# Two-layer transformer trunk with retention, stick-breaking attention and SwiGLU

A Trainium2 kernel in Tile, and a series of changes to it. Each change is traced through the code, then its result is given.

The residual stream is kept feature-major in eight resident `x` tiles of 128 by 512, and each of the two layers runs `mixer` and then `ffn`. Weight units arrive by DMA in `raw` and are split on ScalarE and VectorE into float32r high and low parts, so that `mm3` or `mm3_swapped` forms each weight product from three TensorE matmuls into a PSUM bank. Stick-breaking attention is cut into steps by `ORDER`, and each call of `beside` runs the next piece, while one is left, between the projections and the retention work. Working tiles share tags: 37 buffers in `slots`, 17 in `low` and four banks each in `psg` and `psa`. A tile takes its buffer at its first write, in code order within a tag, and gives it back after its last reader, while semaphores between engines are generated from the recorded accesses.

## The reference

~~~python
import jax, jax.numpy as jnp
from jax import lax
import numpy as np
D_MODEL = 1024
BATCH = 1
SEQ = 512
DEPTH = 2
RET_HEADS = 4
RET_DK = 128
RET_DV = 256
RET_QK = RET_HEADS * RET_DK
RET_V = RET_HEADS * RET_DV
RET_CHUNK = 128
ROPE_BASE = 10000.0
SB_HEADS = 8
SB_DH = 64
SB_W = SB_HEADS * SB_DH
SB_BLOCK = 128
FF = ((8 * D_MODEL + 3 * 256 - 1) // (3 * 256)) * 256
NORM_EPS = 1e-6
IN_SPLITS = (RET_QK, RET_QK, RET_V, RET_V, SB_W, SB_W, SB_W, D_MODEL, D_MODEL)
IN_COLS = sum(IN_SPLITS)
kernel_name = "hybrid_retention_stickbreaking_gated"
def _rmsnorm(x, g):
    x32 = x.astype(jnp.float32)
    y = x32 * lax.rsqrt(jnp.mean(x32 * x32, axis=-1, keepdims=True) + NORM_EPS)
    return (y * g.astype(jnp.float32)).astype(x.dtype)
def _split_cols(p):
    offs = np.cumsum(IN_SPLITS)[:-1].tolist()
    return jnp.split(p, offs, axis=-1)
def _rope(x):
    S, d = x.shape[1], x.shape[-1]
    half = d // 2
    pos = jnp.arange(S, dtype=jnp.float32)
    inv = 1.0 / (ROPE_BASE ** (jnp.arange(half, dtype=jnp.float32) / half))
    ang = pos[:, None] * inv[None, :]
    cos = jnp.cos(ang)[None, :, None, :]
    sin = jnp.sin(ang)[None, :, None, :]
    x32 = x.astype(jnp.float32)
    x1, x2 = x32[..., :half], x32[..., half:]
    return jnp.concatenate([x1 * cos - x2 * sin, x1 * sin + x2 * cos], axis=-1)
def _retention_chunkwise(q, k, v):
    B, S, H, DK = q.shape
    DV = v.shape[-1]
    C = RET_CHUNK
    N = S // C
    log_g = jnp.log1p(-jnp.exp2(-5.0 - jnp.arange(H, dtype=jnp.float32)))
    q = q.reshape(B, N, C, H, DK)
    k = k.reshape(B, N, C, H, DK)
    v = v.reshape(B, N, C, H, DV)
    i = jnp.arange(C, dtype=jnp.float32)
    diff = i[:, None] - i[None, :]
    dec = jnp.where(diff[None] >= 0,
                    jnp.exp(log_g[:, None, None] * jnp.maximum(diff, 0.0)[None]), 0.0)
    scores = jnp.einsum('bnihd,bnjhd->bnhij', q, k) * dec[None, None]
    o_intra = jnp.einsum('bnhij,bnjhe->bnihe', scores, v)
    k_dec = jnp.exp(log_g[:, None] * (C - 1.0 - i)[None, :])
    kv = jnp.einsum('bnjhd,hj,bnjhe->nbhde', k, k_dec, v)
    chunk_dec = jnp.exp(log_g * C)[None, :, None, None]
    def step(R, kv_n):
        return chunk_dec * R + kv_n, R
    _, R_prev = lax.scan(step, jnp.zeros((B, H, DK, DV), jnp.float32), kv)
    q_dec = jnp.exp(log_g[:, None] * (i + 1.0)[None, :])
    o_cross = jnp.einsum('bnihd,nbhde,hi->bnihe', q, R_prev, q_dec)
    return (o_intra + o_cross).reshape(B, S, H, DV)
def _head_norm(y):
    mu = jnp.mean(y, axis=-1, keepdims=True)
    var = jnp.mean(jnp.square(y - mu), axis=-1, keepdims=True)
    return (y - mu) * lax.rsqrt(var + NORM_EPS)
def _stick_breaking(q, k, v):
    B, S, H, d = q.shape
    scale = d ** -0.5
    outs = []
    for blk in range(S // SB_BLOCK):
        start, end = blk * SB_BLOCK, (blk + 1) * SB_BLOCK
        qb = q[:, start:end]
        kk = k[:, :end]
        vv = v[:, :end]
        z = jnp.einsum('bqhd,bkhd->bhqk', qb, kk).astype(jnp.float32) * scale
        q_pos = start + jnp.arange(SB_BLOCK)
        k_pos = jnp.arange(end)
        mask = (k_pos[None, :] < q_pos[:, None])[None, None]
        log_beta = jax.nn.log_sigmoid(z)
        log_one_minus = jnp.where(mask, jax.nn.log_sigmoid(-z), 0.0)
        suffix = lax.cumsum(log_one_minus, axis=3, reverse=True) - log_one_minus
        A = jnp.where(mask, jnp.exp(log_beta + suffix), 0.0)
        outs.append(jnp.einsum('bhqk,bkhd->bqhd', A.astype(v.dtype), vv))
    return jnp.concatenate(outs, axis=1)
def _mixer(h, w_in, w_ret_o, w_sb_o, w_out):
    B, S, _ = h.shape
    proj = jnp.einsum('bsd,df->bsf', h, w_in)
    rq, rk, rv, rg, sq, sk, sv, gr, gs = _split_cols(proj)
    rq = _rope(rq.reshape(B, S, RET_HEADS, RET_DK))
    rk = _rope(rk.reshape(B, S, RET_HEADS, RET_DK)) * (RET_DK ** -0.5)
    rv = rv.reshape(B, S, RET_HEADS, RET_DV).astype(jnp.float32)
    ret = _head_norm(_retention_chunkwise(rq, rk, rv)).reshape(B, S, RET_V).astype(h.dtype)
    ret = ret * jax.nn.silu(rg)
    ret = jnp.einsum('bsv,vd->bsd', ret, w_ret_o)
    sb = _stick_breaking(sq.reshape(B, S, SB_HEADS, SB_DH),
                         sk.reshape(B, S, SB_HEADS, SB_DH),
                         sv.reshape(B, S, SB_HEADS, SB_DH)).reshape(B, S, SB_W)
    sb = jnp.einsum('bsv,vd->bsd', sb, w_sb_o)
    merged = jax.nn.sigmoid(gr) * ret + jax.nn.sigmoid(gs) * sb
    return jnp.einsum('bsd,de->bse', merged, w_out)
def _swiglu(h, w_gate_up, w_down):
    gu = jnp.einsum('bsd,df->bsf', h, w_gate_up)
    g, u = gu[..., :FF], gu[..., FF:]
    return jnp.einsum('bsf,fd->bsd', jax.nn.silu(g) * u, w_down)
def setup_inputs(seed: int = 0) -> dict:
    key = jax.random.key(seed)
    ks = jax.random.split(key, 10)
    f32 = jnp.float32
    def w(k, shape, fan_in):
        return jax.random.normal(k, shape, f32) * (fan_in ** -0.5)
    return {
        "x": jax.random.normal(ks[0], (BATCH, SEQ, D_MODEL), f32),
        "norm_mix": 1.0 + 0.02 * jax.random.normal(ks[1], (DEPTH, D_MODEL), f32),
        "w_in": w(ks[2], (DEPTH, D_MODEL, IN_COLS), D_MODEL),
        "w_ret_o": w(ks[3], (DEPTH, RET_V, D_MODEL), RET_V),
        "w_sb_o": w(ks[4], (DEPTH, SB_W, D_MODEL), SB_W),
        "w_out": w(ks[5], (DEPTH, D_MODEL, D_MODEL), D_MODEL),
        "norm_ffn": 1.0 + 0.02 * jax.random.normal(ks[6], (DEPTH, D_MODEL), f32),
        "w_gate_up": w(ks[7], (DEPTH, D_MODEL, 2 * FF), D_MODEL),
        "w_down": w(ks[8], (DEPTH, FF, D_MODEL), FF),
        "norm_final": 1.0 + 0.02 * jax.random.normal(ks[9], (D_MODEL,), f32),
    }
def reference(x, norm_mix, w_in, w_ret_o, w_sb_o, w_out, norm_ffn, w_gate_up, w_down, norm_final):
    h = x
    for layer in range(DEPTH):
        hn = _rmsnorm(h, norm_mix[layer])
        h = h + _mixer(hn, w_in[layer], w_ret_o[layer], w_sb_o[layer], w_out[layer])
        hn = _rmsnorm(h, norm_ffn[layer])
        h = h + _swiglu(hn, w_gate_up[layer], w_down[layer])
    return _rmsnorm(h, norm_final)
_drawn_inputs = setup_inputs
def setup_inputs(seed=0):
    import zlib
    import numpy as np
    out = dict(_drawn_inputs(seed))
    spreads = {}
    factors = {'norm_ffn': 2.759, 'norm_final': 2.853}
    for name, (base, spread) in spreads.items():
        noise = np.random.default_rng([zlib.crc32(name.encode()), seed]).standard_normal(out[name].shape)
        drawn = base * np.exp(spread * noise) if base else spread * noise
        out[name] = __import__('jax').numpy.asarray(drawn.astype(out[name].dtype))
    for name, factor in factors.items():
        out[name] = (out[name] * factor).astype(out[name].dtype)
    return out
~~~

## The kernel

This version passes the check below.

~~~python
from contextlib import ExitStack
import numpy as np
import concourse.bass as bass
import concourse.tile as tile
from concourse import mybir
from concourse._compat import with_exitstack
F32 = mybir.dt.float32
F32R = mybir.dt.float32r
I32 = mybir.dt.int32
BF16 = mybir.dt.bfloat16
AF = mybir.ActivationFunctionType
ALU = mybir.AluOpType
P = 128
D = 1024
T = 512
L = 2
KC = D // P
NT = T // P
RH, DK, DV = 4, 128, 256
SH, SD = 8, 64
FF = 2816
NF = FF // P
EPS = 1e-6
NEG = -1e30
ORDER = "S0 A0 B0 C0 S1 T0 A1 V0+B1 C1 S2 T1 A2 V1+B2 C2 S3 T2 A3 V2+B3 C3 -0 T3 V3"
DOWN = [(0, 8), (8, 15), (15, 22)]
class Trunk:
    def __init__(self, ctx, tc):
        self.tc, self.nc = tc, tc.nc
        pool = lambda name, bufs, **k: ctx.enter_context(tc.tile_pool(name=name, bufs=bufs, **k))
        self.const = pool("const", 1)
        self.xgp = pool("xgp", 1)
        self.wp = pool("wp", 3)
        self.low = pool("low", 17)
        self.rawp = pool("rawp", 3)
        self.res = pool("res", 1)
        self.sm = pool("sm", 2)
        self.slots = pool("slots", 37)
        self.psg = pool("psg", 4, space=bass.MemoryType.PSUM)
        self.psa = pool("psa", 4, space=bass.MemoryType.PSUM)
    def unit(self, src, n=1024):
        nc = self.nc
        raw = self.rawp.tile([P, 1024], F32, name="raw", tag="raw")
        with self.tc.issue_after(self.last_load):
            nc.sync.dma_start(out=raw[:, :n], in_=src)
        hi = self.wp.tile([P, 1024], F32R, name="whi", tag="whi")
        nc.scalar.activation(hi[:, :n], raw[:, :n], AF.Copy)
        lo = self.wp.tile([P, 1024], F32R, name="wlo", tag="wlo")
        nc.vector.tensor_tensor(out=lo[:, :n], in0=raw[:, :n], in1=hi[:, :n], op=ALU.subtract)
        return hi, lo
    def slot(self, name, dt=F32, low=False):
        return (self.low if low else self.slots).tile([P, T], dt, name=name, tag="low" if low else "slot")
    def bank(self):
        return self.psg.tile([P, T], F32, name="g", tag="g")
    def abank(self):
        return self.psa.tile([P, T], F32, name="a", tag="a")
    def mm3(self, out, ah, al, bh, bl, start, stop):
        mm = self.nc.tensor.matmul
        mm(out, lhsT=ah, rhs=bh, start=start, stop=False)
        mm(out, lhsT=ah, rhs=bl, start=False, stop=False)
        mm(out, lhsT=al, rhs=bh, start=False, stop=stop)
    def feature_tile(self, src, xs, ps=None, first=True, last=True, off=0):
        n = len(xs)
        hi, lo = self.unit(src, n * P) if not isinstance(src, tuple) else src
        if ps is None:
            ps = self.bank()
        for c, (xh, xl) in enumerate(xs):
            s = slice(off + c * P, off + (c + 1) * P)
            self.mm3(ps, hi[:, s], lo[:, s], xh, xl, first and c == 0, last and c == n - 1)
        return ps
    def token_tiles(self, srcs, xs, beside):
        ps = [self.bank() for _ in range(NT)]
        for u, src in enumerate(srcs):
            hi, lo = self.unit(src)
            for t in range(NT):
                for c in range(2):
                    xh, xl = xs[2 * u + c]
                    ts, s = slice(t * P, (t + 1) * P), slice(c * T, (c + 1) * T)
                    first, last = u == 0 and c == 0, u == KC // 2 - 1 and c == 1
                    self.mm3_swapped(ps[t], xh[:, ts], xl[:, ts], hi[:, s], lo[:, s], first, last)
            if u < len(srcs) - 1:
                beside()
        return ps
    def mm3_swapped(self, out, ah, al, bh, bl, start, stop):
        mm = self.nc.tensor.matmul
        mm(out, lhsT=ah, rhs=bh, start=start, stop=False)
        mm(out, lhsT=al, rhs=bh, start=False, stop=False)
        mm(out, lhsT=ah, rhs=bl, start=False, stop=stop)
    def rsqrt(self, v, new, on_act=False):
        nc = self.nc
        a, y = new("rs_a"), new("rs_y")
        yi = y.bitcast(I32)
        nc.vector.tensor_single_scalar(out=yi, in_=v.bitcast(I32), scalar=1, op=ALU.logical_shift_right)
        nc.vector.tensor_scalar(out=yi, in0=yi, scalar1=-1, scalar2=0x5F3759DF, op0=ALU.mult, op1=ALU.add)
        for _ in range(3):
            if on_act:
                nc.scalar.activation(a, y, AF.Square)
            else:
                nc.vector.tensor_tensor(out=a, in0=y, in1=y, op=ALU.mult)
            nc.vector.scalar_tensor_tensor(out=a, in0=a, scalar=-0.5, in1=v, op0=ALU.mult, op1=ALU.mult)
            nc.vector.scalar_tensor_tensor(out=y, in0=a, scalar=1.5, in1=y, op0=ALU.add, op1=ALU.mult)
        return y
    def rms_rows(self, acc, width, on_act=True):
        ps = self.abank()
        for i, part in enumerate(self.split(acc, "acc")):
            self.nc.tensor.matmul(ps, lhsT=self.onesr, rhs=part, start=i == 0, stop=i == 1)
        v = self.slot("rs_v")
        self.nc.vector.tensor_scalar(out=v, in0=ps, scalar1=1.0 / width, scalar2=EPS, op0=ALU.mult, op1=ALU.add)
        return self.rsqrt(v, self.slot, on_act)
    def rms_tokens(self, accs, width, ts=range(NT)):
        n = len(ts)
        ps = self.bank()
        for j, t in enumerate(ts):
            for i, acc in enumerate(accs):
                self.nc.tensor.matmul(ps[:, j : j + 1], lhsT=acc[:, t * P : (t + 1) * P], rhs=self.ones[:, 0:1], start=i == 0, stop=i == len(accs) - 1)
        v = self.sm.tile([P, NT], F32, name="rs_v", tag="rs_v")[:, :n]
        self.nc.vector.tensor_scalar(out=v, in0=ps[:, :n], scalar1=1.0 / width, scalar2=EPS, op0=ALU.mult, op1=ALU.add)
        return self.rsqrt(v, lambda name: self.sm.tile([P, NT], F32, name=name, tag=name)[:, :n])
    def start_norm(self, which):
        self.norm_col = which
        self.acc = None
        self.xs = []
    def feed(self, c, square=True):
        nc, x, g = self.nc, self.x[c], self.norms[:, self.norm_col * KC + c : self.norm_col * KC + c + 1]
        xh = self.xgp.tile([P, T], F32R, name=f"xh{c}", tag=f"xh{c}")
        nc.scalar.activation(xh, x, AF.Copy, scale=g)
        xl = self.xgp.tile([P, T], F32R, name=f"xl{c}", tag=f"xl{c}")
        nc.vector.scalar_tensor_tensor(out=xl, in0=x, scalar=g, in1=xh, op0=ALU.mult, op1=ALU.subtract)
        self.xs.append((xh, xl))
        if square:
            self.square(c)
    def load_start(self, xT, norms, wf):
        nc = self.nc
        self.first = {}
        self.tc.keep_in_program_order(nc.scalar.preload_act_table_set("natural_log_exp_and_others"))
        def load(t, src):
            self.last_load = self.tc.keep_in_program_order(nc.sync.dma_start(out=t, in_=src)).ins
        def half(i, k):
            raw, hi, lo = self.slot("raw"), self.slot("whi", F32R), self.slot("wlo", F32R)
            load(raw, wf[8 + i][:, k * T : (k + 1) * T])
            nc.scalar.activation(hi, raw, AF.Copy)
            nc.vector.tensor_tensor(out=lo, in0=raw, in1=hi, op=ALU.subtract)
            self.first[i, k] = hi, lo
        self.start_norm(0)
        nc.scalar.dma_start(out=self.norms, in_=norms)
        for c in range(KC):
            load(self.x[c], xT[c * P : (c + 1) * P, :])
            self.feed(c, square=False)
            if c % 4 == 0:
                half(0, c // 4)
                half(1, c // 4)
            elif c % 4 == 1:
                half(2, c // 4)
                half(3, c // 4)
        for c in range(KC):
            self.square(c)
    def first_tiles(self):
        ps = [self.bank() for _ in range(4)]
        for c, (xh, xl) in enumerate(self.xs):
            for i in range(4):
                hi, lo = self.first[i, c // 4]
                s = slice(c % 4 * P, (c % 4 + 1) * P)
                self.mm3(ps[i], hi[:, s], lo[:, s], xh, xl, c == 0, c == KC - 1)
            if c == 4:
                rb = self.rms_rows(self.acc, D, on_act=False)
        return ps, rb
    def square(self, c):
        nc, x = self.nc, self.x[c]
        if self.acc is None:
            self.acc = self.sm.tile([P, T], F32, name="acc", tag="acc", bufs=1)
            nc.scalar.activation(self.acc, x, AF.Square)
        else:
            sq = self.sm.tile([P, T], F32, name="sq", tag="sq", bufs=2)
            nc.scalar.activation(sq, x, AF.Square)
            nc.gpsimd.tensor_tensor(out=self.acc, in0=self.acc, in1=sq, op=ALU.add)
    def split(self, src, name, low=False):
        nc = self.nc
        h, l = self.slot(name + "_h", F32R, low), self.slot(name + "_l", F32R, low)
        nc.scalar.activation(h, src, AF.Copy)
        nc.vector.tensor_tensor(out=l, in0=src, in1=h, op=ALU.subtract)
        return h, l
    def mixer(self, wf, wt, wsb, wro, wout, tabs, dec):
        nc, xs, slot = self.nc, self.xs, self.slot
        if self.first:
            first, rb = self.first_tiles()
        else:
            first = [self.feature_tile(wf[8], xs)]
            rb = self.rms_rows(self.acc, D)
        def scaled(u, name):
            ps = self.feature_tile(wf[u], xs)
            t = slot(name)
            nc.vector.tensor_tensor(out=t, in0=ps, in1=rb, op=ALU.mult)
            return t
        s_q, s_k = [], []
        for i in range(4):
            ps = first[i] if i < len(first) else self.feature_tile(wf[8 + i], xs)
            t = slot("sq")
            if self.first:
                nc.scalar.activation(t, ps, AF.Copy)
                ps = t
            nc.vector.scalar_tensor_tensor(out=t, in0=ps, scalar=SD**-0.5, in1=rb, op0=ALU.mult, op1=ALU.mult)
            s_q.append(t)
        self.first = None
        for i in range(4):
            s_k.append(scaled(12 + i, "sk"))
        s_v = []
        cosr, sinr = slot("cosr"), slot("sinr")
        for i, t in enumerate((cosr, sinr)):
            nc.scalar.dma_start(out=t, in_=tabs[i])
            nc.vector.tensor_tensor(out=t, in0=t, in1=rb, op=ALU.mult)
        qk = {}
        def rope(which, pr):
            u = which * 4 + pr * 2
            a = self.feature_tile(wf[u], xs)
            beside()
            b = self.feature_tile(wf[u + 1], xs)
            t = [slot("rt") for _ in range(4)]
            for ti, (s, tab) in zip(t, ((a, cosr), (b, sinr), (a, sinr), (b, cosr))):
                nc.vector.tensor_tensor(out=ti, in0=s, in1=tab, op=ALU.mult)
            for j in range(2):
                dst, s = slot("qk"), slice(64 * j, 64 * j + 64)
                nc.vector.tensor_tensor(out=dst[0:64, :], in0=t[0][s, :], in1=t[1][s, :], op=ALU.subtract)
                nc.vector.tensor_tensor(out=dst[64:128, :], in0=t[2][s, :], in1=t[3][s, :], op=ALU.add)
                qk[which, 2 * pr + j] = dst
            beside()
        vc = {}
        def values(half):
            ps = self.token_tiles([wt[half * 4 + i] for i in range(4)], xs, beside)
            for t in range(NT):
                v, (h, l) = slot("v"), (slot("vc_h", F32R, True), slot("vc_l", F32R, True))
                vc[t, half] = h, l
                for j in range(2):
                    c = slice(j * DV, (j + 1) * DV)
                    s = self.sm.tile([P, 1], F32, name="vs", tag="vs")
                    nc.scalar.activation(v[:, c], ps[t][:, c], AF.Copy, scale=ytok[:, t : t + 1], accum_out=s)
                    m = self.sm.tile([P, 1], F32, name="vm", tag="vm")
                    nc.vector.tensor_single_scalar(out=m, in_=s, scalar=-1.0 / DV, op=ALU.mult)
                    nc.scalar.activation(h[:, c], v[:, c], AF.Identity, bias=m)
                    nc.vector.scalar_tensor_tensor(out=l[:, c], in0=v[:, c], scalar=m, in1=h[:, c], op0=ALU.add, op1=ALU.subtract)
        sbx = []
        if self.norm_col:
            self.tc.keep_in_program_order(nc.scalar.preload_act_table_set("natural_log_exp_and_others"))
        ops = {}
        def stacked(pr):
            q, k = s_q[pr], s_k[pr]
            ops[pr] = []
            for j in range(2):
                m, o = slice(64 * j, 64 * j + 64), slice(64 - 64 * j, 128 - 64 * j)
                qq, kk, kl = slot("qq", F32R), slot("kk", F32R), slot("kl", F32R)
                nc.scalar.activation(kk[m, :], k[m, :], AF.Copy)
                nc.scalar.activation(qq[m, :], q[m, :], AF.Copy)
                nc.vector.tensor_tensor(out=qq[o, :], in0=q[m, :], in1=qq[m, :], op=ALU.subtract)
                nc.scalar.activation(kk[o, :], k[m, :], AF.Copy)
                for r in (m, o):
                    nc.vector.tensor_tensor(out=kl[r, :], in0=k[m, :], in1=kk[m, :], op=ALU.subtract)
                ops[pr].append((qq, kk, kl))
        at, cx = {}, {}
        def stick_weights(pr, kind):
            for j in range(2):
                parts = {"A": [(3, 0)], "B": [(2, 0)], "C": [(1, 0), (0, 256)]}[kind]
                n = T if kind == "A" else T - P
                zb = self.abank()
                z = zb[:, :n]
                qq, kk, kl = ops[pr][j]
                for i, o in parts:
                    w, qs = (i + 1) * P, slice(i * P, (i + 1) * P)
                    u = max(w, 2 * P)
                    nc.tensor.matmul(zb[:, o : o + u], lhsT=qq[:, qs], rhs=kk[:, :u], start=True, stop=False, skip_group_check=True)
                    nc.tensor.matmul(zb[:, o : o + u], lhsT=qq[:, qs], rhs=kl[:, :u], start=False, stop=False, skip_group_check=True)
                    nc.tensor.matmul(z[:, o + w - P : o + w], lhsT=self.identb, rhs=self.maskb, start=False, stop=True, skip_group_check=True)
                    cx[pr, j, i] = (kind, j, o)
                w, s = slot("w")[:, :n], slot("z")[:, :n]
                nc.scalar.activation(w, z, AF.Abs)
                nc.scalar.activation(w, w, AF.Exp, scale=-1.0)
                nc.scalar.activation(w, w, AF.Ln, bias=1.0)
                nc.vector.scalar_tensor_tensor(out=w, in0=z, scalar=0.0, in1=w, op0=ALU.max, op1=ALU.add)
                keep = self.keep[kind == "C"][:, :n]
                nc.vector.tensor_tensor_scan(out=s[:, ::-1], data0=keep[:, ::-1], data1=w[:, ::-1], initial=0.0, op0=ALU.mult, op1=ALU.subtract)
                nc.vector.tensor_tensor(out=s, in0=z, in1=s, op=ALU.add)
                self.last_exp = nc.scalar.activation(s, s, AF.Exp).ins
                at[pr, kind, j] = s
        place = {}
        def stick_turn(pr):
            groups = [("K0", [(0, 0, 0)]), ("K1", [(1, 0, 0)]), ("L0", [(0, 1, 0), (0, 3, 384)]), ("L1", [(1, 1, 0), (1, 3, 384)]), ("M", [(0, 2, 0), (1, 2, 256)])]
            for name, parts in groups:
                ps, t = self.abank(), slot("at")
                for j, kb, o in parts:
                    for i in range(kb, NT):
                        kind, _, zo = cx[pr, j, i]
                        nc.tensor.transpose(out=ps[:, o + (i - kb) * P : o + (i - kb + 1) * P], in_=at[pr, kind, j][:, zo + kb * P : zo + (kb + 1) * P], identity=self.ident)
                    place[pr, j, kb] = t[:, o : o + (NT - kb) * P]
                if name[0] == "K":
                    nc.vector.tensor_copy(t, ps)
                else:
                    nc.scalar.activation(t, ps, AF.Copy)
        def stick_values(pr):
            o = self.abank()
            for kb in range(NT):
                for j in range(2):
                    h = 2 * pr + j
                    nc.tensor.matmul(o[64 * j : 64 * j + 64, kb * P :], lhsT=s_v[kb][:, h * SD : (h + 1) * SD], rhs=place[pr, j, kb], start=kb == 0, stop=kb == NT - 1)
            sbx.append(self.split(o, "sb"))
        ro, sqs = {}, []
        parts, ret = {}, {}
        def retention_split(h):
            parts[h] = [self.split(qk[i, h], "rqk") for i in range(2)]
        def retention_weights(h):
            q, k = qk[0, h], qk[1, h]
            (qh, ql), (kh, kl) = parts[h]
            at = ret[h] = []
            for j in range(NT):
                n, o = T - j * P, 0 if j < NT - 1 else P
                ps, ks = self.abank()[:, :n], slice(j * P, (j + 1) * P)
                if o:
                    nc.tensor.matmul(ps, lhsT=k[:, ks], rhs=q[:, j * P :], start=True, stop=True)
                else:
                    self.mm3(ps, kh[:, ks], kl[:, ks], qh[:, j * P :], ql[:, j * P :], True, True)
                a, ah, al = slot("sc"), slot("sc_h", F32R), slot("sc_l", F32R)
                nc.vector.tensor_tensor(out=a[:, o : o + n], in0=ps, in1=self.dec[h][:, :n], op=ALU.mult)
                if o:
                    nc.gpsimd.memset(a[:, :o], 0.0)
                ah, al, a = (t[:, : o + n] for t in (ah, al, a))
                nc.scalar.activation(ah, a, AF.Copy)
                nc.vector.tensor_tensor(out=al, in0=a, in1=ah, op=ALU.subtract)
                at.append((T - o - n, ah, al))
        def retention_values(h):
            sq2 = []
            for e in range(2):
                ps = self.abank()
                for j, (o, ah, al) in enumerate(ret[h]):
                    c = slice((h % 2) * DV + e * P, (h % 2) * DV + (e + 1) * P)
                    vh, vl = vc[j, h // 2]
                    self.mm3(ps[:, o:], vh[:, c], vl[:, c], ah, al, j == 0, j == NT - 1)
                o, s = slot("ro"), slot("rsq")
                nc.scalar.activation(o, ps, AF.Copy)
                nc.scalar.activation(s, ps, AF.Square)
                ro[2 * h + e] = o
                sq2.append(s)
            nc.gpsimd.tensor_tensor(out=sq2[0], in0=sq2[0], in1=sq2[1], op=ALU.add)
            sqs.append(sq2[0])
        def pieces():
            for steps in ORDER.split():
                for step in steps.split("+"):
                    kind, pr = step[0], int(step[1])
                    if kind == "S":
                        stacked(pr)
                    elif kind == "T":
                        stick_turn(pr)
                    elif kind == "V":
                        stick_values(pr)
                    elif kind in "ABC":
                        stick_weights(pr, kind)
                yield
        ytok = self.sm.tile([P, NT], F32, name="ytok", tag="ytok")
        ps = self.abank()
        for t in range(NT):
            nc.tensor.transpose(out=ps[:, t * P : (t + 1) * P], in_=rb[:, t * P : (t + 1) * P], identity=self.ident)
        nc.vector.tensor_copy(ytok, ps[:, ::P])
        todo = pieces()
        beside = lambda: next(todo, None)
        ps = self.token_tiles([wt[8 + i] for i in range(4)], xs, beside)
        for t in range(NT):
            v = slot("sv")
            nc.scalar.activation(v, ps[t], AF.Copy, scale=ytok[:, t : t + 1])
            s_v.append(v)
        beside()
        for which in range(2):
            for pr in range(2):
                rope(which, pr)
        for half in range(2):
            values(half)
            beside()
        retention_split(0)
        self.dec = [slot("dec") for _ in range(RH)]
        for h in range(RH):
            nc.scalar.dma_start(out=self.dec[h], in_=dec[h])
        rg, rbh, retx = [], [], []
        def gate(j):
            s = slot("sig")
            with self.tc.issue_after(self.last_exp):
                nc.scalar.activation(s, rg[j], AF.Sigmoid)
            nc.vector.tensor_tensor(out=ro[j], in0=ro[j], in1=rg[j], op=ALU.mult)
            nc.vector.tensor_tensor(out=s, in0=s, in1=rbh[j // 2], op=ALU.mult)
            nc.vector.tensor_tensor(out=ro[j], in0=ro[j], in1=s, op=ALU.mult)
            retx.append(self.split(ro[j], "rt", True))
        for h in range(RH):
            rg.append(scaled(16 + 2 * h, "rg"))
            beside()
            retention_weights(h)
            if h:
                rbh.append(self.rms_rows(sqs[h - 1], DV))
            rg.append(scaled(17 + 2 * h, "rg"))
            beside()
            retention_values(h)
            if h < RH - 1:
                retention_split(h + 1)
        sbo = []
        def attention_out(i, us):
            t = scaled(32 + i, "gs")
            with self.tc.issue_after(self.last_exp):
                nc.scalar.activation(t, t, AF.Sigmoid)
            ps = self.feature_tile(us, sbx, off=(i % 2) * T)
            nc.vector.tensor_tensor(out=t, in0=ps, in1=t, op=ALU.mult)
            sbo.append(t)
        for i in range(8):
            if i % 2 == 0:
                us = self.unit(wsb[i // 2])
            attention_out(i, us)
            if i == 1:
                rbh.append(self.rms_rows(sqs[3], DV))
            gate(i)
        mx = []
        for i in range(8):
            g = scaled(24 + i, "gr")
            nc.scalar.activation(g, g, AF.Sigmoid)
            ps = self.feature_tile(wro[i], retx)
            nc.vector.tensor_tensor(out=g, in0=ps, in1=g, op=ALU.mult)
            nc.vector.tensor_tensor(out=g, in0=g, in1=sbo[i], op=ALU.add)
            mx.append(self.split(g, "mx"))
        for i in range(8):
            ps = self.feature_tile(wout[i], mx)
            nc.vector.tensor_tensor(out=self.x[i], in0=self.x[i], in1=ps, op=ALU.add)
            if i == 0:
                self.start_norm(self.norm_col + 1)
            self.feed(i)
    def ffn(self, wgu, wdn, last):
        nc, xs, slot = self.nc, self.xs, self.slot
        ax = []
        for f in range(NF):
            g = self.feature_tile(wgu[2 * f], xs)
            if f == 0:
                rb = self.rms_rows(self.acc, D)
            gs = slot("g")
            nc.vector.tensor_tensor(out=gs, in0=g, in1=rb, op=ALU.mult)
            nc.scalar.activation(gs, gs, AF.Silu)
            u = self.feature_tile(wgu[2 * f + 1], xs)
            us = slot("u")
            nc.vector.tensor_tensor(out=us, in0=u, in1=rb, op=ALU.mult)
            nc.vector.tensor_tensor(out=us, in0=us, in1=gs, op=ALU.mult)
            ax.append(self.split(us, "a", f < 8))
        for i in range(KC - 1 if last else KC):
            ps = self.bank()
            for a, b in DOWN:
                self.feature_tile(wdn[i][:, a * P : b * P], ax[a:b], ps, a == 0, b == NF)
            nc.vector.tensor_tensor(out=self.x[i], in0=self.x[i], in1=ps, op=ALU.add)
            if i == 0:
                self.start_norm(self.norm_col + 1)
            if last:
                self.square(i)
                self.final_turn(i)
            else:
                self.feed(i)
        return ax
    def final_turn(self, c, lo=0, hi=T):
        nc = self.nc
        if c == 0:
            self.xt = [[self.slot("xt") for _ in range(2)] for _ in range(NT)]
        if c % 4 == 0:
            self.turned = [self.abank() for _ in range(NT)]
        xg = self.slot("xg")
        nc.scalar.activation(xg[:, lo:hi], self.x[c][:, lo:hi], AF.Copy, scale=self.norms[:, 4 * KC + c : 4 * KC + c + 1])
        for t in range(lo // P, hi // P):
            ps = self.turned[t]
            nc.tensor.transpose(out=ps[:, c % 4 * P : (c % 4 + 1) * P], in_=xg[:, t * P : (t + 1) * P], identity=self.ident)
            if c == 3:
                nc.vector.tensor_copy(self.xt[t][0], ps)
    def finish(self, wdn, ax, out):
        nc, c = self.nc, KC - 1
        units = [self.unit(wdn[c][:, a * P : b * P], (b - a) * P) for a, b in DOWN]
        for lo in (0, T // 2):
            hi = lo + T // 2
            ps = self.bank()[:, : T // 2]
            for (a, b), u in zip(DOWN, units):
                self.feature_tile(u, [(h[:, lo:hi], l[:, lo:hi]) for h, l in ax[a:b]], ps, a == 0, b == NF)
            x = self.x[c][:, lo:hi]
            nc.vector.tensor_tensor(out=x, in0=x, in1=ps, op=ALU.add)
            sq = self.slot("sq7")
            nc.scalar.activation(sq[:, lo:hi], x, AF.Square)
            self.final_turn(c, lo, hi)
            ts = range(lo // P, hi // P)
            y = self.rms_tokens([self.acc, sq], D, ts)
            for j, t in enumerate(ts):
                xt, rows = self.xt[t], slice(t * P, (t + 1) * P)
                nc.vector.tensor_scalar(out=xt[0], in0=xt[0], scalar1=y[:, j : j + 1], scalar2=None, op0=ALU.mult)
                nc.scalar.activation(xt[1], self.turned[t], AF.Copy, scale=y[:, j : j + 1])
                nc.sync.dma_start(out=out[rows, 0:T], in_=xt[0])
                nc.scalar.dma_start(out=out[rows, T:D], in_=xt[1])
    def run(self, xT, norms, tabs, dec, sqr, wf, wt, wsb, wro, wout, wgu, wdn, out):
        nc = self.nc
        c = lambda shape, name, dt=F32: self.const.tile(shape, dt, name=name)
        self.norms = c([P, 5 * KC], "norms")
        self.x = [self.res.tile([P, T], F32, name=f"x{i}") for i in range(KC)]
        self.ident, mask, self.ones = (c([P, P], n) for n in ("ident", "mask", "ones"))
        self.load_start(xT, norms, wf[0])
        for i, t in enumerate((self.ident, mask, self.ones)):
            with self.tc.issue_after(self.last_load):
                nc.sync.dma_start(out=t, in_=sqr[i])
        self.identb, self.maskb = (c([P, P], n, BF16) for n in ("identb", "maskb"))
        self.onesr = c([P, P], "onesr", F32R)
        nc.vector.tensor_copy(self.onesr, self.ones)
        nc.gpsimd.tensor_copy(self.identb, self.ident)
        nc.gpsimd.tensor_copy(self.maskb, mask)
        self.keep = []
        for i in range(2):
            t = c([P, T], f"keep{i}", BF16)
            nc.gpsimd.memset(t, 1.0)
            if i:
                nc.gpsimd.memset(t[:, 2 * P - 1 : 2 * P], 0.0)
            self.keep.append(t)
        for l in range(L):
            self.mixer(wf[l], wt[l], wsb[l], wro[l], wout[l], tabs, dec)
            ax = self.ffn(wgu[l], wdn[l], l == L - 1)
        self.finish(wdn[L - 1], ax, out)
@with_exitstack
def trunk(ctx, tc, *args):
    Trunk(ctx, tc).run(*args)
def _constants():
    half = DK // 2
    inv = np.float32(1.0) / (10000.0 ** (np.arange(half) / half)).astype(np.float32)
    ang = (inv[:, None] * np.arange(T, dtype=np.float32)[None, :]).astype(np.float64)
    tabs = np.stack([np.tile(f(ang), (2, 1)) for f in (np.cos, np.sin)])
    log_g = np.log1p(-np.exp2(-5.0 - np.arange(RH)))
    diff = np.arange(T)[None, :] - np.arange(P)[:, None]
    dec = np.exp(log_g[:, None, None] * np.maximum(diff, 0)[None]) * (diff >= 0)[None] * DK**-0.5
    i = np.arange(P)
    sqr = np.stack([np.eye(P), np.where(i[None, :] < i[:, None], 0.0, NEG), np.ones((P, P))])
    return {k: np.ascontiguousarray(v.astype(np.float32)) for k, v in dict(tabs=tabs, dec=dec, sqr=sqr).items()}
def _columns(w, cols):
    k = w.shape[1] // P
    t = w[:, :, cols].reshape(L, k, P, -1, P)
    return np.ascontiguousarray(t.transpose(0, 3, 2, 1, 4)).reshape(L, -1, P, k * P)
def _rows(w, lo, n):
    t = w[:, :, lo : lo + n].reshape(L, KC // 2, 2, P, n // T, T)
    return np.ascontiguousarray(t.transpose(0, 4, 1, 3, 2, 5)).reshape(L, -1, P, 2 * T)
def kernel(**inputs):
    import concourse.bacc as bacc
    from concourse.bass_utils import run_bass_kernel_spmd
    a = {k: np.asarray(v) for k, v in inputs.items()}
    w_in, wgu = a["w_in"], a["w_gate_up"]
    rope = []
    for base in (0, RH * DK):
        for pr in range(2):
            for half in range(2):
                for h in (2 * pr, 2 * pr + 1):
                    rope += list(range(base + h * DK + half * 64, base + h * DK + half * 64 + 64))
    r = lambda lo, n: list(range(lo, lo + n))
    feat = rope + r(3072, 512) + r(3584, 512) + r(2048, 1024) + r(4608, 1024) + r(5632, 1024)
    gu = [c for f in range(NF) for base in (0, FF) for c in r(base + f * P, P)]
    norms = np.stack([a["norm_mix"][0], a["norm_ffn"][0], a["norm_mix"][1], a["norm_ffn"][1], a["norm_final"]])
    arrays = {
        "xT": np.ascontiguousarray(a["x"][0].T),
        "norms": np.ascontiguousarray(norms.reshape(5, KC, P).transpose(2, 0, 1)).reshape(P, 5 * KC),
        **_constants(),
        "wf": _columns(w_in, feat),
        "wt": np.concatenate([_rows(w_in, 1024, 1024), _rows(w_in, 4096, 512)], 1),
        "wsb": np.ascontiguousarray(_columns(a["w_sb_o"], r(0, D)).reshape(L, 4, 2, P, T).transpose(0, 1, 3, 2, 4)).reshape(L, 4, P, 2 * T),
        "wro": _columns(a["w_ret_o"], r(0, D)),
        "wout": _columns(a["w_out"], r(0, D)),
        "wgu": _columns(wgu, gu),
        "wdn": _columns(a["w_down"], r(0, D)),
    }
    nc = bacc.Bacc("TRN2", target_bir_lowering=False, num_devices=1)
    args = [nc.dram_tensor(f"in_{k}", v.shape, F32, kind="ExternalInput").ap() for k, v in arrays.items()]
    args.append(nc.dram_tensor("out", (T, D), F32, kind="ExternalOutput").ap())
    with tile.TileContext(nc) as tc:
        trunk(tc, *args)
    res = run_bass_kernel_spmd(nc, [{f"in_{k}": v for k, v in arrays.items()}], core_ids=[0])
    return res.results[0]["out"][None]
~~~

## The check

Each version is built for the chip and then run in the instruction-level simulator with its race detector on. The run must end, and the outputs must be finite and agree with the reference within bounds. A version can fail by a data race (a PSUM bank conflict among them), a semaphore race, a deadlock, NaN or inf, wrong values, a read of memory that it has not written, or a refusal by the build. The simulator fills memory that was never written with NaN and refuses most reads of bytes that still belong to an earlier tile. Tile gives a tile its slot at its first write; tiles of one tag take their slots in the order in which the code first writes them, while other ready work may be reordered; a deadlock over slots is found when the kernel is built.

## Change 1, to the kernel above

~~~diff
--- before.py
+++ after.py
@@ -35,7 +35,7 @@
         self.rawp = pool("rawp", 3)
         self.res = pool("res", 1)
         self.sm = pool("sm", 2)
-        self.slots = pool("slots", 37)
+        self.slots = pool("slots", 39)
         self.psg = pool("psg", 4, space=bass.MemoryType.PSUM)
         self.psa = pool("psa", 4, space=bass.MemoryType.PSUM)
     def unit(self, src, n=1024):
@@ -283,22 +283,25 @@
         def stick_turn(pr):
             groups = [("K0", [(0, 0, 0)]), ("K1", [(1, 0, 0)]), ("L0", [(0, 1, 0), (0, 3, 384)]), ("L1", [(1, 1, 0), (1, 3, 384)]), ("M", [(0, 2, 0), (1, 2, 256)])]
             for name, parts in groups:
-                ps, t = self.abank(), slot("at")
+                ps = self.abank()
                 for j, kb, o in parts:
                     for i in range(kb, NT):
                         kind, _, zo = cx[pr, j, i]
                         nc.tensor.transpose(out=ps[:, o + (i - kb) * P : o + (i - kb + 1) * P], in_=at[pr, kind, j][:, zo + kb * P : zo + (kb + 1) * P], identity=self.ident)
-                    place[pr, j, kb] = t[:, o : o + (NT - kb) * P]
-                if name[0] == "K":
-                    nc.vector.tensor_copy(t, ps)
-                else:
-                    nc.scalar.activation(t, ps, AF.Copy)
+                th, tl = self.split(ps, "at")
+                for j, kb, o in parts:
+                    place[pr, j, kb] = [t[:, o : o + (NT - kb) * P] for t in (th, tl)]
         def stick_values(pr):
-            o = self.abank()
+            o, todo = self.abank(), []
             for kb in range(NT):
                 for j in range(2):
                     h = 2 * pr + j
-                    nc.tensor.matmul(o[64 * j : 64 * j + 64, kb * P :], lhsT=s_v[kb][:, h * SD : (h + 1) * SD], rhs=place[pr, j, kb], start=kb == 0, stop=kb == NT - 1)
+                    (vh, vl), (ah, al) = (t[:, h * SD : (h + 1) * SD] for t in s_v[kb]), place[pr, j, kb]
+                    ops = ((vh, ah), (vh, al), (vl, ah))
+                    for n, (v, a) in enumerate(ops):
+                        todo.append((kb, n, j, o[64 * j : 64 * j + 64, kb * P :], v, a))
+            for kb, n, j, out, v, a in sorted(todo, key=lambda x: x[:3]):
+                nc.tensor.matmul(out, lhsT=v, rhs=a, start=kb == 0 and n == 0, stop=kb == NT - 1 and n == 2)
             sbx.append(self.split(o, "sb"))
         ro, sqs = {}, []
         parts, ret = {}, {}
@@ -360,8 +363,9 @@
         beside = lambda: next(todo, None)
         ps = self.token_tiles([wt[8 + i] for i in range(4)], xs, beside)
         for t in range(NT):
-            v = slot("sv")
-            nc.scalar.activation(v, ps[t], AF.Copy, scale=ytok[:, t : t + 1])
+            v, y = (slot("sv_h", F32R), slot("sv_l", F32R)), ytok[:, t : t + 1]
+            nc.scalar.activation(v[0], ps[t], AF.Copy, scale=y)
+            nc.vector.scalar_tensor_tensor(out=v[1], in0=ps[t], scalar=y, in1=v[0], op0=ALU.mult, op1=ALU.subtract)
             s_v.append(v)
         beside()
         for which in range(2):
~~~

Attention weights and `s_v` values become float32r high and low pairs, `stick_values` forms each product from three matmuls sorted by `kb`, term and head, and `slots` grows from 37 to 39. Two things are to be checked: whether 39 slots fit SBUF and cover every tile live at once, and whether the float32r matmuls into both 64-partition halves of `o` are accepted and accumulate separately.

A `[P, T]` tile takes 2 KiB per partition, so 39 `slots` take 78 KiB. With `low` 34, `xgp` 32, `wp` 24, `res` 16, `rawp` 12, `sm` about 6 and `const` under 5, the sum stays below 208 KiB, the usable size on the Trainium skill's SBUF page. At `T3`, beside the `z` tiles that its transposes release, `slots` holds `rb`, eight `qk`, four `dec`, head 0's four `rqk`, one `rg`, three `sb` pairs and four `sv` pairs: 32. Five `at` pairs, all kept until `V3`, make 42.

Seven `at` tiles fit, and the low part of `L1` waits. The banks of `L1` and `M` stay full, and the first two score banks of `retention_weights(0)` wait for `sc` slots behind it. All four `psa` banks are held. The third score tile waits, and `V3`, whose `o` comes after it, can free no `at` or `sv`. The circle is closed.

The halves of `o` lie in different quadrants, and by the skill's PSUM page a `start` clears only the quadrants written, so they accumulate separately.

Verdict: it deadlocks.

Result: the version deadlocked.

~~~text
DeadlockException: Deadlock detected!
Tile at_l_2027 (needed by I-2029, InstTensorTensor from kernel.py::180) is waiting for a slot of tag 'slot' of pool 'slots' (bufs=39); all of that tag's slots are held by at_h_1999, at_h_2008, at_h_2017, at_h_2026, at_l_2000, at_l_2009, at_l_2018, dec_1953, dec_1954, dec_1955, dec_1956, qk_1143, qk_1146, qk_1282, qk_1285, qk_833, qk_836, qk_980, qk_983, rg_1992, rqk_h_1945, rqk_h_1949, rqk_l_1946, rqk_l_1950, rs_y_298, sb_h_1011, sb_h_1373, sb_h_1763, sb_l_1012, sb_l_1374, sb_l_1764, sv_h_697, sv_h_701, sv_h_705, sv_h_709, sv_l_698, sv_l_702, sv_l_706, sv_l_710.
Tile a_2059 (needed by I-2060, InstMatmult from kernel.py::59) is waiting for a slot of tag 'a' (without tag= or offset=, a tile's tag is its name) of pool 'psa' (bufs=4); all of that tag's slots are held by a_2021, a_2030, a_2039, a_2049.
[cut]
~~~

## Change 2, to the kernel above

~~~diff
--- before.py
+++ after.py
@@ -266,8 +266,7 @@
                     w, qs = (i + 1) * P, slice(i * P, (i + 1) * P)
                     u = max(w, 2 * P)
                     nc.tensor.matmul(zb[:, o : o + u], lhsT=qq[:, qs], rhs=kk[:, :u], start=True, stop=False, skip_group_check=True)
-                    nc.tensor.matmul(zb[:, o : o + u], lhsT=qq[:, qs], rhs=kl[:, :u], start=False, stop=False, skip_group_check=True)
-                    nc.tensor.matmul(z[:, o + w - P : o + w], lhsT=self.identb, rhs=self.maskb, start=False, stop=True, skip_group_check=True)
+                    nc.tensor.matmul(zb[:, o : o + u], lhsT=qq[:, qs], rhs=kl[:, :u], start=False, stop=True, skip_group_check=True)
                     cx[pr, j, i] = (kind, j, o)
                 w, s = slot("w")[:, :n], slot("z")[:, :n]
                 nc.scalar.activation(w, z, AF.Abs)
~~~

The matmul that adds `maskb` through `identb` to the diagonal block of each score tile in `stick_weights` is removed, and the `kl` matmul now carries `stop=True`. Two things are to be checked: whether keys at or after the query contribute nothing to the scan and to the final weights, and whether the accumulation in `zb` is complete and closed before `z` is read.

The constant `np.where(i[None, :] < i[:, None], 0.0, NEG)` holds `NEG` wherever the key is not before the query, and the removed matmul was its only way into `z`. `keep` is 1.0 except at column 255 for kind `C`, where it restarts the sum between two parts, so it masks no key.

Row r of a diagonal block now carries 128 - r forbidden keys. The scan starts from the last key and subtracts their `w`, which is 0.69 for a score of zero; at such scores row 0 subtracts about 89 before it reaches any earlier key, and the weights of those keys vanish under `AF.Exp`. The forbidden keys themselves get nonzero weights, and `stick_turn` passes the whole diagonal block to `stick_values`. The reference gives them exactly zero.

In `zb` the `kk` matmul starts and the `kl` matmul adds and stops, and `AF.Abs` reads `z` after both. In kind `C` the first part is complete before the second starts on other columns. The sums are complete, but they are unmasked scores, so the output is wrong.

Verdict: it gives wrong values.

Result: the version gave wrong values.

~~~text
output 0 (1, 512, 1024): relative error 7.240e-01 (under 2e-2 is asked for); farthest at (0, 324, 109): 5.006646633148193 for -4.978577136993408
~~~

## Change 3, to the kernel above

~~~diff
--- before.py
+++ after.py
@@ -283,22 +283,25 @@
         def stick_turn(pr):
             groups = [("K0", [(0, 0, 0)]), ("K1", [(1, 0, 0)]), ("L0", [(0, 1, 0), (0, 3, 384)]), ("L1", [(1, 1, 0), (1, 3, 384)]), ("M", [(0, 2, 0), (1, 2, 256)])]
             for name, parts in groups:
-                ps, t = self.abank(), slot("at")
+                ps = self.abank()
                 for j, kb, o in parts:
                     for i in range(kb, NT):
                         kind, _, zo = cx[pr, j, i]
                         nc.tensor.transpose(out=ps[:, o + (i - kb) * P : o + (i - kb + 1) * P], in_=at[pr, kind, j][:, zo + kb * P : zo + (kb + 1) * P], identity=self.ident)
-                    place[pr, j, kb] = t[:, o : o + (NT - kb) * P]
-                if name[0] == "K":
-                    nc.vector.tensor_copy(t, ps)
-                else:
-                    nc.scalar.activation(t, ps, AF.Copy)
+                th, tl = self.split(ps, "at")
+                for j, kb, o in parts:
+                    place[pr, j, kb] = [t[:, o : o + (NT - kb) * P] for t in (th, tl)]
         def stick_values(pr):
-            o = self.abank()
+            o, todo = self.abank(), []
             for kb in range(NT):
                 for j in range(2):
                     h = 2 * pr + j
-                    nc.tensor.matmul(o[64 * j : 64 * j + 64, kb * P :], lhsT=s_v[kb][:, h * SD : (h + 1) * SD], rhs=place[pr, j, kb], start=kb == 0, stop=kb == NT - 1)
+                    (vh, vl), (ah, al) = (t[:, h * SD : (h + 1) * SD] for t in s_v[kb]), place[pr, j, kb]
+                    ops = ((vh, ah), (vh, al), (vl, ah))
+                    for n, (v, a) in enumerate(ops):
+                        todo.append((kb, n, j, o[64 * j : 64 * j + 64, kb * P :], v, a))
+            for kb, n, j, out, v, a in sorted(todo, key=lambda x: x[:3]):
+                nc.tensor.matmul(out, lhsT=v, rhs=a, start=kb == 0 and n == 0, stop=kb == NT - 1 and n == 2)
             sbx.append(self.split(o, "sb"))
         ro, sqs = {}, []
         parts, ret = {}, {}
@@ -360,8 +363,9 @@
         beside = lambda: next(todo, None)
         ps = self.token_tiles([wt[8 + i] for i in range(4)], xs, beside)
         for t in range(NT):
-            v = slot("sv")
-            nc.scalar.activation(v, ps[t], AF.Copy, scale=ytok[:, t : t + 1])
+            v, y = (slot("sv_h", F32R), slot("sv_l", F32R)), ytok[:, t : t + 1]
+            nc.scalar.activation(v[0], ps[t], AF.Copy, scale=y)
+            nc.vector.scalar_tensor_tensor(out=v[1], in0=ps[t], scalar=y, in1=v[0], op0=ALU.mult, op1=ALU.subtract)
             s_v.append(v)
         beside()
         for which in range(2):
~~~

`stick_turn` now splits the turned weights into float32r pairs, `s_v` is held as pairs too, and `stick_values` issues three matmuls per product, while `slots` stays at 37. Two things are to be checked: whether the float32r matmuls writing `o[64 * j : 64 * j + 64]` are legal for both heads, and whether 37 slots let every added tile's first write proceed.

Each new matmul takes two `F32R` operands, as `mm3` does, and writes the same slice of `o` as before: partitions 0 to 63 for `j` 0, 64 to 127 for `j` 1. The Trainium skill's PSUM page says a starting matmul clears only the quadrants it writes and that groups in different quadrants are independent. The two heads therefore accumulate apart.

At `T3`, `slots` holds `rb`, eight `qk`, four `dec`, four `rqk`, one `rg`, six `sb` and eight `sv` tiles: 32. The transposes of `K0`, `K1`, `L0` and `L1` fill the four `psa` banks and release the `z` tiles of kind `C`. Those of `A3` and `B3`, four tiles, are still to be read by `M`: 36.

The high part of `K0` takes slot 37, and its low part waits. Without it the `K0` bank is not released, and the splits of the other three banks come later in slot order. `M` therefore gets no bank, the four `z` tiles are never released, and the low part waits on them. The build finds this deadlock.

Verdict: it deadlocks.

Result: the version deadlocked.

~~~text
DeadlockException: Deadlock detected!
Tile a_2030 (needed by I-2031, InstMatmult from kernel.py::290) is waiting for a slot of tag 'a' (without tag= or offset=, a tile's tag is its name) of pool 'psa' (bufs=4); all of that tag's slots are held by a_1994, a_2003, a_2012, a_2021.
Tile at_l_2000 (needed by I-2002, InstTensorTensor from kernel.py::180) is waiting for a slot of tag 'slot' of pool 'slots' (bufs=37); all of that tag's slots are held by at_h_1999, dec_1953, dec_1954, dec_1955, dec_1956, qk_1143, qk_1146, qk_1282, qk_1285, qk_833, qk_836, qk_980, qk_983, rg_1992, rqk_h_1945, rqk_h_1949, rqk_l_1946, rqk_l_1950, rs_y_298, sb_h_1011, sb_h_1373, sb_h_1763, sb_l_1012, sb_l_1374, sb_l_1764, sv_h_697, sv_h_701, sv_h_705, sv_h_709, sv_l_698, sv_l_702, sv_l_706, sv_l_710, z_1687, z_1700, z_1772, z_1785.
[cut]
~~~

## Change 4, to the kernel above

~~~diff
--- before.py
+++ after.py
@@ -409,10 +409,12 @@
             if i == 1:
                 rbh.append(self.rms_rows(sqs[3], DV))
             gate(i)
-        mx = []
+        gr, mx = [], []
         for i in range(8):
-            g = scaled(24 + i, "gr")
-            nc.scalar.activation(g, g, AF.Sigmoid)
+            gr.append(scaled(24 + i, "gr"))
+            nc.scalar.activation(gr[i], gr[i], AF.Sigmoid)
+        for i in range(8):
+            g = gr[i]
             ps = self.feature_tile(wro[i], retx)
             nc.vector.tensor_tensor(out=g, in0=ps, in1=g, op=ALU.mult)
             nc.vector.tensor_tensor(out=g, in0=g, in1=sbo[i], op=ALU.add)
~~~

The eight `gr` gates are all projected and passed through the sigmoid in a first loop, and a second loop does the `wro` products, the merge with `sbo` and the `mx` splits. Two things are to be checked: whether `slots` can hold eight `gr` tiles beside `sbo` and the growing `mx`, and whether each `gr[i]` stays intact until its own merge reads it.

When `gate(7)` is done, `sbx`, `ro` and `rg` have had their last readers, and `retx` lies in `low`. `slots` then needs to keep only `rb` and eight `sbo` tiles. The first loop adds eight `gr` tiles: 17. In iteration i of the second loop 8 - i `gr` and 8 - i `sbo` tiles remain beside 2i + 2 `mx` tiles, which is 18 in every iteration. Even with `rb`, whose last reader is the eighth `gr` multiply, this is 19 of 37.

A `gr` tile that must wait for a slot waits only for work earlier in the code, none of which reads a later `gr`. Its `psg` bank is emptied by the multiply with `rb`, and the `wro` banks come after all the `gr` banks in the order of their tag, so no bank is held in a circle.

`gr.append(scaled(24 + i, "gr"))` stores eight separate tiles, and the sigmoid works in place on `gr[i]`. The second loop pairs `gr[i]` with `wro[i]` and `sbo[i]` under the same index. The last readers of the tile are the two instructions of its `mx` split, so its slot passes on only after its own merge.

Verdict: it passes the check.

Result: the version passed the check.

## Change 5, to the kernel above

~~~diff
--- before.py
+++ after.py
@@ -416,7 +416,7 @@
             ps = self.feature_tile(wro[i], retx)
             nc.vector.tensor_tensor(out=g, in0=ps, in1=g, op=ALU.mult)
             nc.vector.tensor_tensor(out=g, in0=g, in1=sbo[i], op=ALU.add)
-            mx.append(self.split(g, "mx"))
+            mx.append(self.split(g, "mx", True))
         for i in range(8):
             ps = self.feature_tile(wout[i], mx)
             nc.vector.tensor_tensor(out=self.x[i], in0=self.x[i], in1=ps, op=ALU.add)
~~~

The high and low parts of `mx` are taken from the `low` pool instead of `slots`. Two things are to be checked: whether the 17 buffers of `low` can serve sixteen `mx` tiles while `retx` is still read by the `wro` products, and whether those products can all finish while any `mx` split, and the `g` tile it reads, waits for a buffer.

Sixteen `retx` tiles occupy `low` when the merge begins, because every `wro` product reads all eight pairs. The high part of the first `mx` pair takes buffer 17, and its low part waits for a `retx` tile. The eighth product is the last reader of each `retx` tile, and as it goes through the pairs they come free. Sixteen `mx` tiles then fit in 17 buffers.

The products do not need a finished split. Each takes one of four `psg` banks and a weight unit, and its bank is emptied by the multiply into `g`, which lives in `slots`. With every split waiting, eight `g` tiles stay live beside at most eight `sbo` tiles and `rb`: 17 of 37. Since other ready work may pass a waiting split, all eight products finish.

The next users of `low` are the `ax` pairs with `f < 8`. They wait until the last `wout` product has read `mx`. Those products precede them in the code and are added straight into `self.x[i]`, so they need no buffer of `low`. Nothing waits in a circle.

Verdict: it passes the check.

Result: the version passed the check.

## Change 6, to the kernel above

~~~diff
--- before.py
+++ after.py
@@ -35,7 +35,7 @@
         self.rawp = pool("rawp", 3)
         self.res = pool("res", 1)
         self.sm = pool("sm", 2)
-        self.slots = pool("slots", 37)
+        self.slots = pool("slots", 39)
         self.psg = pool("psg", 4, space=bass.MemoryType.PSUM)
         self.psa = pool("psa", 4, space=bass.MemoryType.PSUM)
     def unit(self, src, n=1024):
@@ -122,9 +122,9 @@
         self.xs = []
     def feed(self, c, square=True):
         nc, x, g = self.nc, self.x[c], self.norms[:, self.norm_col * KC + c : self.norm_col * KC + c + 1]
-        xh = self.xgp.tile([P, T], F32R, name=f"xh{c}", tag=f"xh{c}")
+        xh = self.slot("xh", F32R, True)
         nc.scalar.activation(xh, x, AF.Copy, scale=g)
-        xl = self.xgp.tile([P, T], F32R, name=f"xl{c}", tag=f"xl{c}")
+        xl = self.slot("xl", F32R, True)
         nc.vector.scalar_tensor_tensor(out=xl, in0=x, scalar=g, in1=xh, op0=ALU.mult, op1=ALU.subtract)
         self.xs.append((xh, xl))
         if square:
~~~

`feed` takes its `xh` and `xl` tiles from the `low` pool instead of dedicated tags in `xgp`, and `slots` grows from 37 to 39. Two things are to be checked: whether the 17 buffers of `low` can hold `xs` alongside `vc`, `retx` and `ax` until each has its last reader, and whether the pools build within SBUF with `xgp` left without tiles.

`load_start` calls `feed` eight times, so `xs` occupies 16 of the 17 buffers of `low`. Its last reader in the first `mixer` is the projection of the eighth `gr`, `scaled(24 + i, "gr")`. Before that, `values(0)` writes `vc`: the high part for `t` 0 takes buffer 17, and the low part has none.

Both `vm` buffers hold the means for `t` 0, which the unwritten low part still has to read. The means for `t` 1 wait for a `vm`, so both `vs` buffers stay held by `t` 1. The activations for `t` 2 need a `vs`, so `ps[2]` and `ps[3]` are never emptied. `values(1)` takes the two free `psg` banks and waits for a third, and the `gr` banks come after it in the same tag. The last read of `xs` cannot happen, so no `low` buffer comes free: the circle is closed.

The size is no obstacle. `xgp` loses sixteen 2 KiB tiles, 32 KiB per partition, and two more `slots` add 4 KiB. The build stops on the `low` buffers at `vc`, ahead of `retx` and `ax`.

Verdict: it deadlocks.

Result: the version deadlocked.

~~~text
DeadlockException: Deadlock detected!
Tile vc_l_1485 (needed by I-1491, InstTensorScalarPtr from kernel.py::239) is waiting for a slot of tag 'low' of pool 'low' (bufs=17); all of that tag's slots are held by vc_h_1484, xh_100, xh_117, xh_134, xh_139, xh_144, xh_161, xh_178, xh_183, xl_102, xl_119, xl_136, xl_141, xl_146, xl_163, xl_180, xl_185.
Tile vm_1503 (needed by I-1504, InstTensorScalarPtr from kernel.py::237) is waiting for a slot of tag 'vm' (without tag= or offset=, a tile's tag is its name) of pool 'sm' (bufs=2); all of that tag's slots are held by vm_1488, vm_1494.
Tile vs_1516 (needed by I-1517, InstActivation from kernel.py::235) is waiting for a slot of tag 'vs' (without tag= or offset=, a tile's tag is its name) of pool 'sm' (bufs=2); all of that tag's slots are held by vs_1501, vs_1507.
[cut]
~~~
